# A change to a kernel

A Trainium2 kernel in raw Bass. Each change is traced through the code before it is run; then its result is given, and at the end why.

## The inputs

From the reference program:

~~~python
D_MODEL = 1024
BATCH = 1
SEQ = 512
DEPTH = 1
DEC_BATCH = 8
DEC_SEQ = 4
PAST_LEN = 4096
PAGE_SIZE = 128
N_HEADS_A = 4
D_A = D_MODEL
HEAD_DIM = D_A // N_HEADS_A
CHUNK = 64
D_B = D_MODEL
CONV_WIDTH = 3
N_KEYS = 128
N_EXPERTS = N_KEYS * N_KEYS
N_RHEADS = 8
D_KEY = 256
D_HALF = D_KEY // 2
TOPK = 16
TOKEN_BLOCK = 128
EPS = 1e-6
IN_COLS = 4 * D_A + 2 * N_HEADS_A + 3 * D_B + 2 * D_MODEL
kernel_name = "hybrid_mlstm_shortconv_peer_step"
_drawn_inputs = setup_inputs
def setup_inputs(seed: int = 0) -> dict:
    key = jax.random.key(seed)
    ks = jax.random.split(key, 24)
    f32 = jnp.float32
    nrm = lambda k, shp, sc: jax.random.normal(k, shp, f32) * sc
    return {
        "x_prompt": nrm(ks[0], (BATCH, SEQ, D_MODEL), 1.0),
        "x_sample": nrm(ks[1], (DEC_BATCH, DEC_SEQ, D_MODEL), 1.0),
        "state_mlstm_C": nrm(ks[2], (DEPTH, DEC_BATCH, N_HEADS_A, HEAD_DIM, HEAD_DIM), HEAD_DIM ** -0.5),
        "state_mlstm_n": nrm(ks[3], (DEPTH, DEC_BATCH, N_HEADS_A, HEAD_DIM), 0.1),
        "state_mlstm_m": nrm(ks[4], (DEPTH, DEC_BATCH, N_HEADS_A), 1.0),
        "state_conv": nrm(ks[5], (DEPTH, DEC_BATCH, CONV_WIDTH - 1, D_B), 1.0),
        "norm_mix": 1.0 + nrm(ks[6], (DEPTH, D_MODEL), 0.05),
        "w_in": nrm(ks[7], (DEPTH, D_MODEL, IN_COLS), D_MODEL ** -0.5),
        "b_if": jnp.concatenate([nrm(ks[8], (DEPTH, N_HEADS_A), 0.1),
                                 3.0 + nrm(ks[9], (DEPTH, N_HEADS_A), 0.5)], axis=-1),
        "head_norm": 1.0 + nrm(ks[10], (DEPTH, N_HEADS_A, HEAD_DIM), 0.05),
        "w_out_a": nrm(ks[11], (DEPTH, D_A, D_MODEL), D_A ** -0.5),
        "w_out_b": nrm(ks[12], (DEPTH, D_B, D_MODEL), D_B ** -0.5),
        "conv_w": nrm(ks[13], (DEPTH, CONV_WIDTH, D_B), CONV_WIDTH ** -0.5),
        "w_o": nrm(ks[14], (DEPTH, D_MODEL, D_MODEL), D_MODEL ** -0.5),
        "norm_ffn": 1.0 + nrm(ks[15], (DEPTH, D_MODEL), 0.05),
        "w_query": nrm(ks[16], (DEPTH, D_MODEL, N_RHEADS * D_KEY), D_MODEL ** -0.5),
        "sub_keys1": nrm(ks[17], (DEPTH, N_RHEADS, N_KEYS, D_HALF), D_HALF ** -0.5),
        "sub_keys2": nrm(ks[18], (DEPTH, N_RHEADS, N_KEYS, D_HALF), D_HALF ** -0.5),
        "expert_u": nrm(ks[19], (DEPTH, N_EXPERTS, D_MODEL), D_MODEL ** -0.5),
        "expert_v": nrm(ks[20], (DEPTH, N_EXPERTS, D_MODEL), N_RHEADS ** -0.5),
        "norm_final": 1.0 + nrm(ks[21], (D_MODEL,), 0.05),
    }
def setup_inputs(seed=0):
    import zlib
    import numpy as np
    out = dict(_drawn_inputs(seed))
    spreads = {}
    factors = {}
    for name, (base, spread) in spreads.items():
        noise = np.random.default_rng([zlib.crc32(name.encode()), seed]).standard_normal(out[name].shape)
        drawn = base * np.exp(spread * noise) if base else spread * noise
        out[name] = __import__('jax').numpy.asarray(drawn.astype(out[name].dtype))
    for name, factor in factors.items():
        out[name] = (out[name] * factor).astype(out[name].dtype)
    return out
~~~

## The kernel

This version passes the check below. Parts that the changes do not touch are left out, as marked.

~~~python
from contextlib import ExitStack
import concourse.bass as bass
from concourse import mybir
F32 = mybir.dt.float32
F32R = mybir.dt.float32r
BF16 = mybir.dt.bfloat16
U32 = mybir.dt.uint32
ALU = mybir.AluOpType
ACT = mybir.ActivationFunctionType
AX_X = mybir.AxisListType.X
P = 128
D = 1024
KT = D // P
SEQ = 512
NSEQ, DSEQ = 8, 4
NSAM = NSEQ * DSEQ
NTOK = SEQ + NSAM
HALF = NTOK // 2
H = 4
DH = D // H
HT = DH // P
SB = SEQ // P
NB = SB + 1
RH = 8
NKEY = 128
TOPK = 16
EPS = 1e-6
NEG = -3.0e38
CHUNKS = NKEY
RING = 4
T_Q, T_K, T_V, T_GB, T_GA, T_CONV = (KT * n for n in range(6))
T_WB, T_O, T_WA, T_WO, T_WQ = (T_CONV + KT * n for n in range(3, 8))
T_U = T_WQ + 2 * RH
T_VV = T_U + CHUNKS
T_END = T_VV + CHUNKS
AHEAD = RING - 1
NG = 128
NX = 32
ND = NTOK - NG - NX
B_START = (0, P, 2 * P, ND + NX, ND)
B_SIZE = (P, P, P, NG, NX)
B_GATHER, B_EXTRA = 3, 4
B_DENSE = (0, 1, 2)
ROUTED = (B_GATHER,) + B_DENSE + (B_EXTRA,)
SLOTS = RH * TOPK
FOLD = P // NX
XSLOTS = SLOTS // FOLD
DOTS = SLOTS + XSLOTS
FETCHES = 2 * DOTS
AREA = 64
CAND = AREA + 4 * (TOPK - 4)
UNIT = 4
GROUPS = 12
GTOK = ND // GROUPS
UPG = GTOK // UNIT
PAIR = 2 * UNIT
PAIRS = ND // PAIR
U1 = 44
SPAN = 5
T_L = T_U + U1
SPREAD_TILES = (3, 10, 18, 26, 34)
EXP_TILES = (6, 13, 21, 29, 37)
TURN_TILES = (17, 25, 33)
ROUTE_DOTS = 4
FETCH_TILES = (9, 17, 25, 33)
GRING = 4
ARING = 2
GSET = 8
OH = 3
BANKS_FREED = (4, 5, 6, 7, 1, 3, 0, 2)
UNITS_PER_TILE = 2
assert ND % (GROUPS * PAIR) == 0 and PAIRS % (SPAN - 1) == 0 and U1 + PAIRS // (SPAN - 1) * SPAN < CHUNKS
assert NSEQ == UNITS_PER_TILE * RING and H * RING == 2 * KT and T_U % RING == 0 and T_L % RING == 0
def pair_of(t):
    g, r = divmod(t - U1, SPAN)
    n = g * (SPAN - 1) + r
    return n if g >= 0 and r < SPAN - 1 and n < PAIRS else None
def rows_of():
    n, out, last = ROUTE_DOTS * len(FETCH_TILES), {}, None
    for t in range(U1 - AHEAD, CHUNKS - 1):
        if last is not None and t < last + 3:
            continue
        m = 1 if t % 4 == 0 else 2
        if n < DOTS:
            m = min(m, DOTS - n)
        out[t] = (n, n + m)
        n += m
        if n == DOTS:
            last = t
    return out, last, n
OUTS = {
# ... lines 92 to 95 left out
def build(nc, x, urows, vrows, wtiles, wgate, keysT, c0T, n0T, m0, conv0, vecs, bif, outs):
    ctx = ExitStack()
    with ctx:
        def sem(name):
            return ctx.enter_context(nc.semaphore(name))
        A = KT * NTOK * 4
        base = (nc.sbuf_base + 63) // 64 * 64
        at = {"p": base}
        def put(name, shape, dt=F32, offset=None):
            size = 2 if dt is BF16 else 4
            for s in shape[1:]:
                size *= s
            if offset is None:
                offset = at["p"]
                at["p"] += (size + 31) // 32 * 32
            return nc.alloc_sbuf_tensor_at(name, list(shape), dt, offset=offset)
# ... lines 112 to 123 left out
        G_MIX, G_HEAD, G_CONV, G_FFN, G_FINAL = 0, 1, 2, 5, 6
# ... lines 125 to 138 left out
        R = [R0 + k * A for k in range(8)]
        T0 = R0 + 8 * A
        TSIZE = nc.sbuf_usable_end - T0
        L0 = R[7] + 2 * D * 4
        def act_buf(name, k, dt=F32):
            return put(name, [P, KT, 2, HALF], dt, R[k])
        def flat(t):
            return t[:, :, :, :].rearrange("p k a b -> p k (a b)")
        X = act_buf("x_in", 0)
        H_hi, H_lo = act_buf("h_hi", 1, F32R), act_buf("h_lo", 2, F32R)
        Q, K = act_buf("q", 3), act_buf("k", 4)
        VT = act_buf("v_feature", 0)
        HN = act_buf("hn", 0)
# ... lines 152 to 154 left out
        k_sam = put("k_sam", [P, D], F32, R[7])
        v_sam = put("v_sam", [P, D], F32, R[7] + D * 4)
        S_hi, S_lo = act_buf("s_hi", 3, F32R), act_buf("s_lo", 4, F32R)
        SG = put("sg", [P, 2 * KT, 2, HALF], F32, R[5])
        M1 = SG
        M_hi = act_buf("m_hi", 7, F32R)
        M_lo = H_hi
        X_again = act_buf("x_again", 2)
        X2 = act_buf("x2", 0)
        sq_ffn, sq_final = act_buf("sq_ffn", 3), act_buf("sq_final", 1)
        rs = put("rs", [P, 2, HALF], F32, T0 + 2 * 2176)
        ht = [put(f"ht{n}", [P, 2, HALF], F32, T0 + (3 + n) * 2176) for n in range(2)]
        wg_raw = put("wg_raw", [P, KT, P], F32, T0 + 5 * 2176)
        wg_hi = put("wg_hi", [P, KT, P], F32R, R[4])
        wg_lo = put("wg_lo", [P, KT, P], F32R, R[4] + 4096)
        XG_hi, XG_lo = act_buf("xg_hi", 5, F32R), act_buf("xg_lo", 6, F32R)
        sq_mix = act_buf("sq_mix", 1)
        GB = R[5]
        grow = [put(f"grow{n}", [64, NTOK], F32, GB + n * 2176) for n in range(12)]
        M_row = put("m_stab", [H, NTOK], F32, T0)
        E_row = put("e_row", [H, NTOK], F32, T0 + 2176)
        W = [put(f"w_sc{n}", [P, SB * SEQ - P * (SB * (SB - 1) // 2)], F32, T0 + 4352 + n * 5120)
# ... lines 177 to 181 left out
        STR = 4
# ... lines 183 to 190 left out
        ROWS = [slice(n * NSAM, (n + 1) * NSAM) for n in range(3)]
# ... lines 192 to 209 left out
        E0 = R[3]
# ... lines 211 to 217 left out
        G_st = [put(f"g_st{n}", [P, NKEY, GTOK], F32, E0 + n * NKEY * GTOK * 4) for n in range(2)]
        e0 = E0 + 51200
        spare = E0 + 2 * NKEY * GTOK * 4
        erow = [put(f"erow{n}", [P, D], F32, e0 + n * 4096) for n in range(GRING)]
        e0 += GRING * 4096
        h_tok = put("h_tok", [P, D], F32, e0)
        y_tok = put("y_tok", [P, D], F32, e0)
        e0 += 4096
        A_ring = [put(f"a_ring{n}", [P, ND], F32, e0 + n * ND * 4) for n in range(ARING)]
        e0 += ARING * ND * 4
        ht_x = put("ht_x", [P, KT, P], F32, e0)
        i21T = put("i21T", [P, 2, ND], F32, e0)
        gT = put("gT", [P, ND], F32, e0 + 2 * ND * 4)
        e0 += 3 * ND * 4
        h_x = put("h_x", [P, D], F32, e0)
        y_x = put("y_x", [P, D], F32, e0)
        e0 += 4096
        oh_at = (e0, e0 + 8192, spare)
        O2A1 = [put(f"o2a1_{n}", [P, 2, PAIR, NKEY], F32, oh_at[n]) for n in range(OH)]
        O2 = [t[:, 0, :, :] for t in O2A1]
        A1 = [t[:, 1, :, :] for t in O2A1]
        P_lo = [put(f"p_lo{n}", [P, 2, ND], F32R, e0 + n * 2 * ND * 4) for n in range(2)]
# ... lines 240 to 253 left out
        e0 += 1536
        x_idx = put("x_idx", [P, XSLOTS], U32, e0)
        x_gate = put("x_gate", [P, XSLOTS], F32, e0 + 128)
        x_act = put("x_act", [P, XSLOTS], F32, e0 + 256)
        unfold = put("unfold", [P, NX], F32, e0 + 384)
        place16 = put("place16", [P, TOPK, TOPK], BF16, e0 + 512)
        assert e0 + 1024 <= nc.sbuf_usable_end, (e0 + 1024, nc.sbuf_usable_end)
        first, last = GROUPS % 2, (GROUPS - 1) % 2
        pa_at = E0 + first * NKEY * GTOK * 4
        PA = [put(f"pa{n}", [P, 2, ND], F32, pa_at + n * 2 * ND * 4) for n in range(2)]
        PG = [put(f"pg{n}", [P, GROUPS, GSET * GTOK], F32, (E0 + last * NKEY * GTOK * 4, spare)[n]) for n in range(2)]
        P_hi = [put(f"p_hi{n}", [P, 2, ND], F32R, pa_at + (4 + 2 * n) * ND * 4) for n in range(2)]
        assert 8 * ND <= NKEY * GTOK and GSET * ND <= NKEY * GTOK and spare + GSET * ND * 4 <= E0 + 51200
        assert TSIZE >= 15 * 1024, TSIZE
        A_dram = nc.dram_tensor("a_scratch", (CHUNKS // 2, P, 2, ND), F32).ap()
        G_dram = nc.dram_tensor("g_scratch", (GROUPS, P, NKEY, GTOK), F32).ap()
        pair = [ctx.enter_context(nc.psum_tensor(f"pair{n}", [P, 1024], F32)) for n in range(4)]
        pv = [t[:, :].rearrange("p (a b) -> p a b", a=2)[:, :, 0:HALF] for t in pair]
        def bank(n):
            return pair[n // 2][:, 512 * (n % 2):512 * (n % 2) + 512]
        x_in = [sem(f"x_loaded{k}") for k in range(KT)]
        vec_in, consts_in = sem("vec_loaded"), sem("consts_loaded")
        xh_made, xl_made, rs_made = sem("xh_made"), sem("xl_made"), sem("rs_made")
        wg_in = sem("gate_weights_loaded")
# ... lines 278 to 281 left out
        tile_done = sem("tile_done")
        out_used = sem("out_used")
        masks_step, masks_made = sem("masks_step"), sem("masks_made")
        sq_made, sq_used, ssq_done, std_made = sem("sq_made"), sem("sq_used"), sem("ssq_done"), sem("std_made")
# ... lines 286 to 316 left out
        sm_arg, sm_exp, choice_made = sem("softmax_arg"), sem("softmax_exp"), sem("choice_made")
        ct_done, ct_used = sem("choice_turned"), sem("choice_kept")
        htok_done, idx_made = sem("h_turned"), sem("row_indices_made")
        rows_in = [sem(f"rows_in{n}") for n in range(GRING)]
        rows_used, row_gelu = sem("rows_used"), sem("row_gelu")
        onehot_made, onehot_gated = sem("onehot_made"), sem("onehot_gated")
        g_done, g_used = sem("gate_units_done"), sem("gate_units_used")
        g_stored = [sem(f"g_stored{n}") for n in range(2)]
        a_stored = [sem(f"a_stored{n}") for n in range(ARING)]
        pa_in = [sem(f"pa_in{n}") for n in range(2)]
        pg_in = [sem(f"pg_in{n}") for n in range(2)]
        p_made, p_hi_made, p_lo_made = sem("p_made"), sem("p_hi_made"), sem("p_lo_made")
        down_done, y_used, yt_done = sem("down_done"), sem("y_used"), sem("y_turned")
        y_made, stored = sem("y_made"), sem("stored")
        def wait_lo(eng, t):
            if t < T_L:
                eng.wait_ge(lo_made, t + 1)
            else:
                eng.wait_ge(lo2_made, t - T_L + 1)
        block = ctx.enter_context(nc.Block())
        @block.sync
        def _(sp):
            sp.dma_start(vec[:, :, :], vecs).then_inc(vec_in, 16)
            def load_x(k):
                sp.dma_start(flat(X)[:, k, :], x[:, k, :]).then_inc(x_in[k], 16)
            def load_tile(group, r):
                sp.dma_start(w_raw[r][:, :, :], wtiles[group * RING + r]).then_inc(raw_in[r], 16)
            def load_tiles(first, last):
                with sp.Fori(first, last) as i:
                    for r in range(RING):
                        sp.wait_ge(lo_made, i * RING + (r - RING + 1))
                        load_tile(i, r)
# ... lines 349 to 363 left out
            def load_c0(i, u):
                sp.dma_start(c0_ring[u % STR][:, :, :], c0T[i * NSEQ + u]).then_inc(c0_in[u % STR], 16)
            def states(i, last):
                for r in range(RING):
                    sp.wait_ge(lo_made, i * RING + (T_GB + r + 1))
                    load_tile(i + (T_GB // RING + 1), r)
                    for u in range(UNITS_PER_TILE * r, UNITS_PER_TILE * (r + 1)):
                        sp.wait_ge(cn_made, i * NSEQ + (u + 3))
                        sp.dma_start(outs["o_cs"][i * NSEQ + u], cn_ring[u % STR][:, :, :]).then_inc(cn_stored[u % STR], 16)
                        if not last or u + STR < NSEQ:
                            load_c0(i, u + STR)
# ... lines 375 to 382 left out
            load_tiles((T_WA + RING) // RING, (T_WO + RING) // RING)
            sp.wait_ge(t_lo, KT * 3)
            sp.dma_start(keys_sb[:, :, :], keysT).then_inc(keys_in, 16)
            load_tiles((T_WO + RING) // RING, (T_L + RING) // RING)
            def load_late(t):
                wait_lo(sp, t - RING)
                sp.dma_start(w_raw[t % RING][:, :, :], wtiles[t]).then_inc(raw_in[t % RING], 16)
            for t in range(T_L + RING, T_VV):
                load_late(t)
            def load_a(i):
                for c in (2 * i, 2 * i + 1):
                    sp.wait_ge(a_stored[c % ARING], 16 * (c // ARING + 1))
                sp.dma_start(PA[i % 2][:, :, :], A_dram[i]).then_inc(pa_in[i % 2], 16)
            def load_g(k):
                sp.dma_start(PG[k % 2][:, :, :],
                             G_dram[:, :, GSET * k:GSET * (k + 1), :].rearrange("g p c t -> p g (c t)")).then_inc(pg_in[k % 2], 16)
            sp.wait_ge(g_stored[first], 16 * (GROUPS // 2))
            for i in range(2):
                load_a(i)
                load_late(T_VV + 2 * i)
                if i == 0:
                    sp.wait_ge(g_stored[last], 16 * ((GROUPS + 1) // 2))
                    load_g(0)
                load_late(T_VV + 2 * i + 1)
            for i in range(2, CHUNKS // 2):
                load_late(T_VV + 2 * i)
                sp.wait_ge(p_lo_made, i - 1)
                load_a(i)
                load_late(T_VV + 2 * i + 1)
                if 2 * i % GSET == GSET - 2 and 2 * i + 2 < CHUNKS:
                    sp.wait_ge(p_made, i + 1 - GSET // 2)
                    load_g(2 * i // GSET + 1)
            n_out = 0
            for name, src, ready, count in (
                ("o_np", np_sb[:, :], n_used, H), ("o_mp", mp_sb[:, :], rows_made, 1),
                ("o_ms", ms_sb[:, :], rows_made, 1), ("o_ns", ns_sb[:, :, :], sam_hn, 1),
                ("o_convp", convp_sb[:, :, :], t_lo, KT), ("o_convs", convs_sb[:, :, :, :], t_lo, KT),
            ):
                sp.wait_ge(ready, count)
                sp.dma_start(outs[name], src).then_inc(stored, 16)
                n_out += 1
# ... lines 424 to 460 left out
            def low_part(i, r):
                pool.wait_ge(hi_made, i * RING + (r + 1))
                nc.gpsimd.tensor_tensor(w_lo[r % RING][:, :, :], w_raw[r % RING][:, :, :],
                                        w_hi[r % RING][:, :, :].bitcast(F32), ALU.subtract).then_inc(lo_made, 1)
# ... lines 465 to 467 left out
            def fetch(n):
                if n >= GRING:
                    pool.wait_ge(rows_used, n - GRING + 1)
                table, s = (urows, n) if n < DOTS else (vrows, n - DOTS)
                if n == SLOTS:
                    pool.wait_ge(idx_made, 2)
                column = row_idx[:, s:s + 1] if s < SLOTS else x_idx[:, s - SLOTS:s - SLOTS + 1]
                pool.indirect_dma_start(out=erow[n % GRING][:, :], out_offset=None, in_=table[:, :],
                                        in_offset=bass.IndirectOffsetOnAxis(ap=column, axis=0)
                                        ).then_inc(rows_in[n % GRING], 16)
# ... lines 478 to 488 left out
        def _(pe):
            def project(i, t, hi, lo, before=None, after=None):
# ... lines 491 to 493 left out
                for k in range(KT):
# ... lines 495 to 502 left out
                    if k == KT - 1:
                        mm.then_inc(tile_done, 1)
                    if after is not None:
                        after(k)
            def project_all(t0, n, hi, lo, ready=None):
                if ready is not None:
                    for r in range(RING):
                        project(0, t0 + r, hi, lo, before=lambda k: r == 0 and pe.wait_ge(ready[0], ready[1] + k + 1))
                with pe.Fori(0 if ready is None else 1, n // RING) as i:
                    for r in range(RING):
                        project(i, t0 + r, hi, lo)
            def sum_squares(base, out, part, order=range(KT)):
                for n, k in enumerate(order):
                    pe.wait_ge(sq_made, base + n + 1)
                    for a in range(2):
                        mm = nc.tensor.matmul(out[:, 512 * a:512 * a + HALF], ones[:, :], part(k)[:, a, :],
                                              start=(n == 0), stop=(n == KT - 1))
                    mm.then_inc(sq_used, 1)
# ... lines 521 to 547 left out
            for n, (src, b, q) in enumerate(units):
                if n >= 4:
                    m = (n - 4) // 2 + 1
                    pe.wait_ge(tr_v_used if src else tr_k_used, m)
                rows = P if b < SB else NSAM
                for j in range(4):
# ... lines 554 to 559 left out
            def stabiliser(h):
                mm = nc.tensor.matmul(bank(3), sel[0:H, h, :], M_row[:, 0:SEQ], start=True, stop=True)
                mm.then_inc(m_done, 1)
            def head_scores(h):
                for s in range(SB):
                    n = SEQ - s * P
                    dst = bank(off[s] // 512)[:, off[s] % 512:off[s] % 512 + n]
                    for k in range(HT):
                        mm = nc.tensor.matmul(dst, flat(K)[:, h * HT + k, s * P:s * P + P],
                                              flat(Q)[:, h * HT + k, s * P:SEQ], start=(k == 0), stop=(k == HT - 1))
                mm.then_inc(s_done, 1)
# ... lines 571 to 666 left out
                    def after(k):
                        u, rest = divmod(k + 1, KT // UNITS_PER_TILE)
                        if rest == 0:
                            state_unit(i, UNITS_PER_TILE * r + u - 1)
# ... lines 671 to 687 left out
            def scores(i, j):
                out = pair[2 + j % 2]
                pe.wait_ge(out_used, i * RING + (T_WQ + j + 3))
                pe.wait_ge(sc_used, i * RING + (j + 1))
                for b in range(NB):
                    n, at0 = B_SIZE[b], B_START[b]
                    mm = nc.tensor.matmul(out[0:n, b * P:(b + 1) * P],
                                          qT[j % 2][:, :, :].rearrange("p a b -> p (a b)")[:, at0:at0 + n],
                                          keys_sb[:, i * RING + j, :], start=True, stop=True)
                mm.then_inc(sc_done, 1)
# ... lines 698 to 718 left out
            def gate_unit(n):
                pe.wait_ge(onehot_gated, n + 1)
                if n >= 4:
                    pe.wait_ge(g_used, n - 3)
                for q in range(UNIT):
                    j = UNIT * (n % 2) + q
                    mm = nc.tensor.matmul(bank(4 + n % 4)[:, q * NKEY:(q + 1) * NKEY], O2[n // 2 % OH][:, j, :],
                                          A1[n // 2 % OH][:, j, :], start=True, stop=True)
                mm.then_inc(g_done, 1)
            def turn_choice(m):
                b = B_DENSE[m]
                n = B_SIZE[b]
                pe.wait_ge(choice_made, m + 1)
                pe.wait_ge(ct_used, m + 1)
                for j, name in enumerate(("e1", "e2", "gate")):
                    mm = nc.tensor.transpose(bank(1)[:, j * P:j * P + n],
                                             small[f"{name}_{m % 2}"][0:n, :, :].rearrange("p h k -> p (h k)"), ident[0:n, 0:n])
                mm.then_inc(ct_done, 1)
# ... lines 737 to 783 left out
        def _(act):
            links = [0]
            def link(ins):
                links[0] += 1
                ins.then_inc(act_chain, 1)
                act.wait_ge(act_chain, links[0])
            def weights_hi(i, t):
                r = t % RING
                act.wait_ge(raw_in[r], i * 16 + 16 * (t // RING + 1))
                if t >= RING or not isinstance(i, int):
                    act.wait_ge(tile_done, i * RING + (t - RING + 1))
                nc.scalar.activation(w_hi[r][:, :, :], w_raw[r][:, :, :], ACT.Copy).then_inc(hi_made, 1)
            def tile_phase(t0, n, step):
                with act.Fori(0, n // RING) as i:
                    for r in range(RING):
                        weights_hi(i, t0 + r + AHEAD)
                        step(i, t0, r)
            def wait_tile(i, t):
                act.wait_ge(tile_done, i * RING + (t + 1))
                act.wait_ge(out_used, i * RING + (t + 2))
            def squares(src, order, ready, out):
                for k in order:
                    act.wait_ge(*ready(k))
                    nc.scalar.activation(out[:, k, :, :], src[:, k, :, :], ACT.Square).then_inc(sq_made, 1)
            def std(base, p):
                act.wait_ge(sq_used, base + KT)
                act.wait_ge(masks_made, 2)
                nc.scalar.activation(rs[:, :, :], pv[p], ACT.Sqrt, bias=eps_col[:, 0:1],
                                     scale=1.0 / D).then_inc(std_made, 1)
            def high_parts(base, ks=range(KT)):
                for k in ks:
                    act.wait_ge(ht_made, base + k + 1)
                    if base:
                        tokens = ht[k % 2][:, :, :].rearrange("p a b -> p (a b)")
                        nc.scalar.activation(ht_g[:, k, :], tokens[:, ND + NX:NTOK], ACT.Copy)
                        nc.scalar.activation(ht_x[:, k, :].rearrange("p (s t) -> p s t", s=FOLD),
                                             tokens[:, ND:ND + NX].unsqueeze(1).broadcast_to([P, FOLD, NX]), ACT.Copy)
                    nc.scalar.activation(H_hi[:, k, :, :], ht[k % 2][:, :, :], ACT.Copy).then_inc(hh_made, 1)
            act.wait_ge(vec_in, 16)
            for k in range(KT):
# ... lines 824 to 833 left out
            for t in range(T_Q, T_K):
                weights_hi(0, t + AHEAD)
                high_parts(0, range(3 * (t - 1), min(KT, 3 * t)) if t else ())
                if t == 4:
                    act.wait_ge(wg_in, 16)
                    nc.scalar.activation(wg_hi[:, :, :], wg_raw[:, :, :], ACT.Copy).then_inc(wg_hi_made, 1)
            for t in range(T_K, T_V):
                weights_hi(0, t + AHEAD)
# ... lines 842 to 846 left out
                wait_tile(0, t)
                nc.scalar.activation(K[:, t - T_K, :, :], pv[t % 2], ACT.Copy, scale=float(DH) ** -0.5).then_inc(out_used, 1)
                if t == T_K + 3:
                    act.wait_ge(row_args, 3)
# ... lines 851 to 856 left out
            for n in range(2 * NB):
# ... lines 858 to 861 left out
                nc.scalar.activation(dst[:, q * 512:(q + 1) * 512], bank(4 + (2 * n) % 4)[0:rows, :],
                                     ACT.Copy).then_inc(tr_k_used, 1)
            def decays(h):
                w_off = 0
                for s in range(SB):
                    n = SEQ - s * P
                    act.wait_ge(w_arg, SB * h + s + 1)
                    nc.scalar.activation(W[h % 2][:, w_off:w_off + n], W[h % 2][:, w_off:w_off + n], ACT.Exp,
                                         scale=-1.0).then_inc(w_exp, 1)
                    w_off += n
            decays(0)
            for h in range(H):
# ... lines 874 to 888 left out
                nc.scalar.activation(C_out[:, :, :], bank(4).rearrange("p (k v) -> p k v", k=HT),
                                     ACT.Copy).then_inc(cout_made, 1)
                act.wait_ge(cout_made, h + 1)
                act.dma_start(outs["o_cp"][h], C_out[:, :, :]).then_inc(cout_stored, 16)
# ... lines 893 to 897 left out
            nc.scalar.activation(alpha_s[:, :, :], bank(1)[:, 0:P].rearrange("p (h t) -> p h t", h=H),
                                 ACT.Copy).then_inc(sam_al, 1)
            for rows in ROWS[0:2]:
                nc.scalar.activation(k3[rows, :], k_sam[0:NSAM, :], ACT.Copy).then_inc(kv_hi, 1)
            act.wait_ge(sam_arg, 1)
            nc.scalar.activation(Ws[:, :, :], Ws[:, :, :], ACT.Exp, scale=-1.0).then_inc(sam_exp, 1)
            act.wait_ge(vd_made, 1)
            for rows in ROWS[0:3:2]:
                nc.scalar.activation(v3[rows, :], vd[:, :], ACT.Copy).then_inc(kv_hi, 1)
            def step_sigmoid(i, t0, r):
                wait_tile(i, t0 + r)
                nc.scalar.activation(SG[:, i * RING + r, :, :], pv[r % 2], ACT.Sigmoid).then_inc(out_used, 1)
# ... lines 910 to 919 left out
            with act.Fori(0, 2) as i:
                for m in range(4):
                    for q in range(3):
                        t = 3 * m + q
                        weights_hi(3 * i, T_CONV + t + AHEAD)
                        if q == 0:
                            wait_tile(3 * i, T_CONV + t)
                            act.wait_ge(cc_used, i * 4 + (m + 1))
                            nc.scalar.activation(cc_t[:, :, :], pv[t % 2], ACT.Copy).then_inc(out_used, 1)
                        if q == 2:
                            act.wait_ge(t_made, i * 4 + (m + 1))
                            nc.scalar.activation(S_hi[:, i * 4 + m, :, :], tmp[m % 2][:, :, :],
                                                 ACT.Copy).then_inc(t_hi, 1)
            tile_phase(T_WB, KT, lambda i, t0, r: None)
            act.wait_ge(t_lo, KT)
            def step_o(i, t0, r):
                wait_tile(i, t0 + r)
                nc.scalar.activation(so_t[r % 2][:, :, :], pv[r % 2], ACT.Sigmoid).then_inc(out_used, 1)
                act.wait_ge(t_made, i * RING + (KT + r + 1))
                nc.scalar.activation(S_hi[:, i * RING + r, :, :], tmp[r % 2][:, :, :], ACT.Copy).then_inc(t_hi, 1)
            tile_phase(T_O, KT, step_o)
            def step_merge(i, t0, r):
                act.wait_ge(t_made, i * RING + (2 * KT + r + 1))
                nc.scalar.activation(M_hi[:, i * RING + r, :, :], tmp[r % 2][:, :, :], ACT.Copy).then_inc(t_hi, 1)
            tile_phase(T_WA, KT, step_merge)
            def step_square(i, t0, r):
                act.wait_ge(out_used, i * RING + (t0 + r + 3))
                nc.scalar.activation(sq_ffn[:, i * RING + r, :, :], X2[:, i * RING + r, :, :],
                                     ACT.Square).then_inc(sq_made, 1)
# ... lines 949 to 951 left out
            def step_query(i, t0, r):
                wait_tile(i, t0 + r)
                act.wait_ge(sc_done, i * RING + (r + 1))
                nc.scalar.activation(qT[r % 2][:, :, :], pv[r % 2], ACT.Copy).then_inc(out_used, 1)
                if r:
                    keep_scores(i, r - 1)
                else:
                    keep_scores_before(i)
            def keep_scores(i, r):
                act.wait_ge(sc_done, i * RING + (r + 3))
                at = pair[2 + r % 2]
                nc.scalar.activation(S_all[:, 0:B_GATHER, i * RING + r, :],
                                     at[:, 0:B_GATHER * P].rearrange("p (b k) -> p b k", k=NKEY), ACT.Copy)
                for b in range(B_GATHER, NB):
                    n = B_SIZE[b]
                    ins = nc.scalar.activation(S_all[0:n, b, i * RING + r, :], at[0:n, b * P:(b + 1) * P], ACT.Copy)
                ins.then_inc(sc_used, 1)
            def keep_scores_before(i):
                if not isinstance(i, int):
                    keep_scores(i, -1)
# ... lines 972 to 979 left out
            def spread_indices(k):
                n = B_SIZE[ROUTED[k]]
                act.wait_ge(ind_made, k + 1)
                nc.scalar.activation(ind_x[0:n, :, :, :], small["indf"][0:n, :, :].unsqueeze(3)
                                     .broadcast_to([n, 2 * RH, TOPK, TOPK]), ACT.Copy).then_inc(ind_spread, 1)
            def softmax_exp(k):
                n = B_SIZE[ROUTED[k]]
                gate = row_gate[0:NG, :] if k == 0 else small[f"gate_{(k - 1) % 2}"][0:n, :, :]
                act.wait_ge(sm_arg, k + 1)
                nc.scalar.activation(gate, gate, ACT.Exp).then_inc(sm_exp, 1)
            def keep_unit(n):
                act.wait_ge(g_done, n + 1)
                g, col = n // UPG, UNIT * (n % UPG)
                if g >= 2 and col == 0:
                    act.wait_ge(g_stored[g % 2], 16 * (g // 2))
                nc.scalar.activation(G_st[g % 2][:, :, col:col + UNIT], bank(4 + n % 4).rearrange("p (q k) -> p k q", q=UNIT),
                                     ACT.Copy).then_inc(g_used, 1)
                if n % UPG == UPG - 1:
                    act.wait_ge(g_used, n + 1)
                    act.dma_start(G_dram[g], G_st[g % 2][:, :, :]).then_inc(g_stored[g % 2], 16)
            def gate_onehots(m):
                act.wait_ge(onehot_made, m + 1)
                for q in range(PAIR):
                    t = PAIR * m + q
                    ins = nc.scalar.activation(A1[m % OH][:, q, :], A1[m % OH][:, q, :], ACT.Copy, scale=gT[:, t:t + 1])
                    if q % UNIT == UNIT - 1:
                        ins.then_inc(onehot_gated, 1)
            def expert_act(c):
                t = T_U + c
                act.wait_ge(tile_done, t + 1)
                if c >= ARING:
                    act.wait_ge(a_stored[c % ARING], 16 * (c // ARING))
                nc.scalar.activation(A_ring[c % ARING][:, :], pair[t % 2][:, 0:ND], ACT.Gelu).then_inc(out_used, 1)
                act.wait_ge(out_used, t + 3)
                act.dma_start(A_dram[c // 2][:, c % 2, :], A_ring[c % ARING][:, :]).then_inc(a_stored[c % ARING], 16)
            def product_hi(i):
                act.wait_ge(p_made, i + 1)
                if i >= 2:
                    act.wait_ge(down_done, 2 * i - 2)
                nc.scalar.activation(P_hi[i % 2][:, :, :], PA[i % 2][:, :, :], ACT.Copy).then_inc(p_hi_made, 1)
            last_dot = rows_of()[1]
            for c in range(CHUNKS):
                two = pair_of(c)
                weights_hi(0, T_U + c + AHEAD)
                if c in SPREAD_TILES:
                    spread_indices(SPREAD_TILES.index(c))
                if c in EXP_TILES:
                    softmax_exp(EXP_TILES.index(c))
                if pair_of(c + 1) is not None:
                    gate_onehots(pair_of(c + 1))
                if c == last_dot + 2:
                    act.wait_ge(rows_used, DOTS)
                    nc.scalar.activation(row_act[:, :], row_act[:, :], ACT.Gelu)
                    nc.scalar.activation(x_act[:, :], x_act[:, :], ACT.Gelu).then_inc(row_gelu, 1)
                if two is not None:
                    keep_unit(2 * two)
# ... lines 1036 to 1040 left out
            for c in range(CHUNKS):
                t = T_VV + c + AHEAD
                if t < T_END:
# ... lines 1044 to 1046 left out
                    else:
                        act.wait_ge(tile_done, T_VV)
                    nc.scalar.activation(w_hi[t % RING][:, :, :], w_raw[t % RING][:, :, :], ACT.Copy).then_inc(hi_made, 1)
                if c % 2 == 0 and c + 2 < CHUNKS:
                    product_hi(c // 2 + 1)
# ... lines 1052 to 1054 left out
        def _(dve):
            links = [0]
            def link(ins):
                links[0] += 1
                ins.then_inc(dve_chain, 1)
                dve.wait_ge(dve_chain, links[0])
            def inverse(base):
                dve.wait_ge(std_made, base // KT + 1)
                link(nc.vector.reciprocal(rs[:, :, :], rs[:, :, :]))
            def split_low(base, k):
                dve.wait_ge(hh_made, base + k + 1)
                nc.vector.tensor_tensor(H_lo[:, k, :, :], ht[k % 2][:, :, :], H_hi[:, k, :, :].bitcast(F32),
                                        ALU.subtract).then_inc(hl_made, 1)
            def split(src, gain, base, k):
                if k >= 2:
                    dve.wait_ge(hl_made, base + k - 1)
                nc.vector.scalar_tensor_tensor(out=ht[k % 2][:, :, :], in0=src[:, k, :, :], scalar=vec[:, gain, k:k + 1],
                                               in1=rs[:, :, :], op0=ALU.mult, op1=ALU.mult).then_inc(ht_made, 1)
                if k:
                    split_low(base, k - 1)
                if k == KT - 1:
                    split_low(base, k)
# ... lines 1077 to 1084 left out
            for t in range(T_Q, T_K):
                dve.wait_ge(tile_done, t + 1)
                nc.vector.tensor_tensor(Q[:, t, :, :], pv[t % 2], rs[:, :, :], ALU.mult).then_inc(out_used, 1)
                for k in range(3 * (t - 1), min(KT, 3 * t)) if t else ():
# ... lines 1089 to 1095 left out
            F = slice(32, 32 + H)
            HS = slice(0, H)
# ... lines 1098 to 1114 left out
            def sam(t, j):
                return t[HS, SEQ:NTOK].rearrange("p (b j) -> p b j", j=DSEQ)[:, :, j]
# ... lines 1117 to 1139 left out
            def tile_phase(t0, n, step):
                with dve.Fori(0, n // RING) as i:
                    for r in range(RING):
                        dve.wait_ge(tile_done, i * RING + (t0 + r + 1))
                        step(i, r)
            dve.wait_ge(cols_done, 1)
# ... lines 1146 to 1150 left out
            def keep_v(i, r):
                dve.wait_ge(out_used, i * RING + (T_V + r + 2))
                nc.vector.tensor_copy(VT[:, i * RING + r, :, :], pv[r % 2]).then_inc(out_used, 1)
# ... lines 1154 to 1209 left out
            def heads(ap):
                return ap.rearrange("p (h t) -> p h t", h=H)
# ... lines 1212 to 1279 left out
            def low(i, j, n, lo, hi, dst, count):
                dve.wait_ge(t_hi, count)
                nc.vector.tensor_tensor(lo[:, dst, :, :], tmp[n][:, :, :], hi[:, dst, :, :].bitcast(F32),
                                        ALU.subtract).then_inc(t_lo, 1)
                dve.wait_ge(t_lo, count)
# ... lines 1285 to 1290 left out
                    def clink(ins):
                        k0[0] += 1
                        ins.then_inc(dve_chain, 1)
                        dve.wait_ge(dve_chain, i * (4 * conv_steps) + (conv_base + k0[0]))
# ... lines 1295 to 1324 left out
            def step_ha(i, r):
                j = i * RING + r
                dve.wait_ge(out_used, i * RING + (T_O + r + 3))
                nc.vector.tensor_tensor(tmp[r % 2][:, :, :], so_t[r % 2][:, :, :], HN[:, j, :, :],
                                        ALU.mult).then_inc(t_made, 1)
                low(i, j, r % 2, S_lo, S_hi, j, i * RING + (KT + r + 1))
            tile_phase(T_O, KT, step_ha)
            def step_merge(i, r):
                j = i * RING + r
                nc.vector.tensor_tensor(tmp[r % 2][:, :, :], pv[r % 2], SG[:, i * RING + (KT + r), :, :], ALU.mult).then_inc(out_used, 1)
                dve.wait_ge(out_used, i * RING + (T_WA + r + 3))
                nc.vector.tensor_tensor(tmp[r % 2][:, :, :], tmp[r % 2][:, :, :], M1[:, j, :, :],
                                        ALU.add).then_inc(t_made, 1)
                low(i, j, r % 2, M_lo, M_hi, j, i * RING + (2 * KT + r + 1))
# ... lines 1339 to 1438 left out
                def folded(t, q):
                    return t[q * NX:(q + 1) * NX, :].rearrange("p (h k) -> p h k", k=TOPK)
# ... lines 1441 to 1457 left out
            def keep_choice(m):
                b = B_DENSE[m]
                n = B_SIZE[b]
                cols = slice(B_START[b], B_START[b] + n)
                dve.wait_ge(ct_done, m + 1)
                nc.vector.tensor_copy(i21T[:, 1, cols], bank(1)[:, 0:n])
                nc.vector.tensor_copy(i21T[:, 0, cols], bank(1)[:, P:P + n])
                nc.vector.tensor_copy(gT[:, cols], bank(1)[:, 2 * P:2 * P + n]).then_inc(ct_used, 1)
            def dot(n):
                g = erow[n % GRING]
                dve.wait_ge(rows_in[n % GRING], 16 * (n // GRING + 1))
                h, act_of = (h_tok, row_act[:, n:n + 1]) if n < SLOTS else (h_x, x_act[:, n - SLOTS:n - SLOTS + 1])
                nc.vector.tensor_tensor_reduce(out=g[:, :], in0=g[:, :], in1=h[:, :], scale=1.0, scalar=0.0, op0=ALU.mult,
                                               op1=ALU.add, accum_out=act_of).then_inc(rows_used, 1)
            def low_part(t):
                r = t % RING
                dve.wait_ge(hi_made, t + 1)
                nc.vector.tensor_tensor(w_lo[r][:, :, :], w_raw[r][:, :, :], w_hi[r][:, :, :].bitcast(F32),
                                        ALU.subtract).then_inc(lo2_made, 1)
            def onehots(m):
                if m >= OH:
                    dve.wait_ge(g_done, 2 * (m - OH) + 2)
                wide = [P, 2, PAIR, NKEY]
                nc.vector.tensor_tensor(O2A1[m % OH][:, :, :, :], iota[:, :].unsqueeze(1).unsqueeze(1).broadcast_to(wide),
                                        i21T[:, :, PAIR * m:PAIR * (m + 1)].unsqueeze(3).broadcast_to(wide),
                                        ALU.is_equal).then_inc(onehot_made, 1)
# ... lines 1484 to 1491 left out
            def begin_rows():
                dve.wait_ge(row_gelu, 1)
                dve.wait_ge(rows_used, DOTS)
                nc.vector.memset(y_tok[:, :], 0.0)
                nc.vector.memset(y_x[:, :], 0.0)
                nc.vector.tensor_tensor(x_gate[:, :], x_gate[:, :], x_act[:, :], ALU.mult)
                link(nc.vector.tensor_tensor(row_gate[:, :], row_gate[:, :], row_act[:, :], ALU.mult))
            def add_row(n):
                if n == DOTS:
                    begin_rows()
                g, v = erow[n % GRING], n - DOTS
                y, weight = (y_tok, row_gate[:, v:v + 1]) if v < SLOTS else (y_x, x_gate[:, v - SLOTS:v - SLOTS + 1])
                dve.wait_ge(rows_in[n % GRING], 16 * (n // GRING + 1))
                dve.wait_ge(rows_used, n)
                nc.vector.scalar_tensor_tensor(out=y[:, :], in0=g[:, :], scalar=weight, in1=y[:, :], op0=ALU.mult,
                                               op1=ALU.add).then_inc(rows_used, 1)
            def gated(i):
                k, j = divmod(2 * i, GSET)
                dve.wait_ge(pa_in[i % 2], 16 * (i // 2 + 1))
                dve.wait_ge(pg_in[k % 2], 16 * (k // 2 + 1))
                by_group = PA[i % 2][:, :, :].rearrange("p q (g t) -> p q g t", g=GROUPS)
                gates = PG[k % 2][:, :, j * GTOK:(j + 2) * GTOK].rearrange("p g (q t) -> p q g t", q=2)
                nc.vector.tensor_tensor(by_group, by_group, gates, ALU.mult).then_inc(p_made, 1)
            def gated_lo(i):
                dve.wait_ge(p_hi_made, i + 1)
                nc.vector.tensor_tensor(P_lo[i % 2][:, :, :], PA[i % 2][:, :, :], P_hi[i % 2][:, :, :].bitcast(F32),
                                        ALU.subtract).then_inc(p_lo_made, 1)
            rows, _, early = rows_of()
            for t in range(U1 - AHEAD, CHUNKS):
                low_part(T_U + t + AHEAD)
                if pair_of(t + 2) is not None:
                    onehots(pair_of(t + 2))
                for n in range(*rows.get(t, (0, 0))):
                    if n < DOTS:
                        dot(n)
# ... lines 1527 to 1543 left out
            for n, d in enumerate(BANKS_FREED):
                dve.wait_ge(down_done, CHUNKS + n)
                nc.vector.tensor_tensor(flat(X2)[:, d, 0:ND], bank(d)[:, 0:ND], flat(X2)[:, d, 0:ND],
                                        ALU.add).then_inc(y_used, 1)
                if n == KT // 2 - 1:
                    for j, q in enumerate((1, 0)):
                        dve.wait_ge(yt_done, j + 1)
                        nc.vector.tensor_tensor(flat(X2)[:, 4 * q:4 * q + 4, ND + NX:NTOK],
                                                bank(4 + j)[:, 0:4 * NG].rearrange("p (k t) -> p k t", t=NG),
                                                flat(X2)[:, 4 * q:4 * q + 4, ND + NX:NTOK], ALU.add).then_inc(y_used, 1)
                    dve.wait_ge(yt_done, 3)
                    nc.vector.tensor_tensor(flat(X2)[:, :, ND:ND + NX], bank(6)[:, 0:KT * NX].rearrange("p (k t) -> p k t", t=NX),
                                            flat(X2)[:, :, ND:ND + NX], ALU.add).then_inc(y_used, 1)
            inverse(2 * KT)
            for k in BANKS_FREED:
                nc.vector.scalar_tensor_tensor(out=X2[:, k, :, :], in0=X2[:, k, :, :], scalar=vec[:, G_FINAL, k:k + 1],
                                               in1=rs[:, :, :], op0=ALU.mult, op1=ALU.mult).then_inc(y_made, 1)
def kernel(**inputs):
# ... lines 1562 to 1565 left out
    def tiles(w):
        return w.reshape(KT, P, -1, P).transpose(2, 1, 0, 3)
    def by_feature(v):
        return v.reshape(-1, KT, P).transpose(2, 0, 1)
# ... lines 1570 to 1602 left out
    ins = [nc.dram_tensor(f"in_{n}", t.shape, mybir.dt.from_np(t.dtype), kind="ExternalInput").ap()
           for n, t in arrays.items()]
    outs = {n: nc.dram_tensor(n, s, F32, kind="ExternalOutput").ap() for n, s in OUTS.items()}
# ... lines 1606 to 1620 left out
~~~

## The check

Each version is built for the chip and then run in the instruction-level simulator with its race detector on. The run must end, and the outputs must be finite and agree with the reference within bounds. A version can fail by a data race, a semaphore race, a deadlock, NaN or inf, wrong values, a read of memory that it has not written, or a refusal by the build. The simulator fills memory that was never written with NaN and refuses most reads of bytes that still belong to an earlier tile.

## Change 1, to the kernel above

~~~diff
--- before.py
+++ after.py
@@ -65,7 +65,9 @@
 FETCH_TILES = (9, 17, 25, 33)
 GRING = 4
 ARING = 2
-GSET = 8
+GSET = 16
+GPARTS = 4
+A_PAIRS = 48
 OH = 3
 BANKS_FREED = (4, 5, 6, 7, 1, 3, 0, 2)
 UNITS_PER_TILE = 2
@@ -161,7 +163,7 @@
         M_lo = H_hi
         X_again = act_buf("x_again", 2)
         X2 = act_buf("x2", 0)
-        sq_ffn, sq_final = act_buf("sq_ffn", 3), act_buf("sq_final", 1)
+        sq_ffn, sq_final = act_buf("sq_ffn", 3), act_buf("sq_final", 3)
         rs = put("rs", [P, 2, HALF], F32, T0 + 2 * 2176)
         ht = [put(f"ht{n}", [P, 2, HALF], F32, T0 + (3 + n) * 2176) for n in range(2)]
         wg_raw = put("wg_raw", [P, KT, P], F32, T0 + 5 * 2176)
@@ -224,6 +226,7 @@
         y_tok = put("y_tok", [P, D], F32, e0)
         e0 += 4096
         A_ring = [put(f"a_ring{n}", [P, ND], F32, e0 + n * ND * 4) for n in range(ARING)]
+        A_pair = [put(f"a_pair{n}", [P, 2, ND], F32, (e0, E0 + 45056)[n]) for n in range(2)]
         e0 += ARING * ND * 4
         ht_x = put("ht_x", [P, KT, P], F32, e0)
         i21T = put("i21T", [P, 2, ND], F32, e0)
@@ -260,12 +263,13 @@
         assert e0 + 1024 <= nc.sbuf_usable_end, (e0 + 1024, nc.sbuf_usable_end)
         first, last = GROUPS % 2, (GROUPS - 1) % 2
         pa_at = E0 + first * NKEY * GTOK * 4
-        PA = [put(f"pa{n}", [P, 2, ND], F32, pa_at + n * 2 * ND * 4) for n in range(2)]
-        PG = [put(f"pg{n}", [P, GROUPS, GSET * GTOK], F32, (E0 + last * NKEY * GTOK * 4, spare)[n]) for n in range(2)]
-        P_hi = [put(f"p_hi{n}", [P, 2, ND], F32R, pa_at + (4 + 2 * n) * ND * 4) for n in range(2)]
-        assert 8 * ND <= NKEY * GTOK and GSET * ND <= NKEY * GTOK and spare + GSET * ND * 4 <= E0 + 51200
+        assert (first, last) == (0, 1) and pa_at == E0
+        PA = [put(f"pa{n}", [P, 4, ND], F32, pa_at + n * 4 * ND * 4) for n in range(2)]
+        P_hi = [put(f"p_hi{n}", [P, 2, ND], F32R, (pa_at + 8 * ND * 4, R[1])[n]) for n in range(2)]
+        PG = [put(f"pg{n}", [P, GROUPS, GSET * GTOK], F32, (E0 + NKEY * GTOK * 4, R[1] + 2 * ND * 4)[n]) for n in range(2)]
+        assert 10 * ND <= NKEY * GTOK and NKEY * GTOK * 4 + GSET * ND * 4 <= 45056 and (GSET + 2) * ND * 4 <= 2 * A
         assert TSIZE >= 15 * 1024, TSIZE
-        A_dram = nc.dram_tensor("a_scratch", (CHUNKS // 2, P, 2, ND), F32).ap()
+        A_dram = nc.dram_tensor("a_scratch", (CHUNKS // 4, P, 4, ND), F32).ap()
         G_dram = nc.dram_tensor("g_scratch", (GROUPS, P, NKEY, GTOK), F32).ap()
         pair = [ctx.enter_context(nc.psum_tensor(f"pair{n}", [P, 1024], F32)) for n in range(4)]
         pv = [t[:, :].rearrange("p (a b) -> p a b", a=2)[:, :, 0:HALF] for t in pair]
@@ -323,11 +327,14 @@
         g_done, g_used = sem("gate_units_done"), sem("gate_units_used")
         g_stored = [sem(f"g_stored{n}") for n in range(2)]
         a_stored = [sem(f"a_stored{n}") for n in range(ARING)]
+        ap_stored = [sem(f"a_pair_stored{n}") for n in range(2)]
         pa_in = [sem(f"pa_in{n}") for n in range(2)]
         pg_in = [sem(f"pg_in{n}") for n in range(2)]
         p_made, p_hi_made, p_lo_made = sem("p_made"), sem("p_hi_made"), sem("p_lo_made")
         down_done, y_used, yt_done = sem("down_done"), sem("y_used"), sem("y_turned")
         y_made, stored = sem("y_made"), sem("stored")
+        def loaded(i):
+            return PA[i // 2 % 2][:, 2 * (i % 2):2 * (i % 2) + 2, :]
         def wait_lo(eng, t):
             if t < T_L:
                 eng.wait_ge(lo_made, t + 1)
@@ -389,29 +396,41 @@
                 sp.dma_start(w_raw[t % RING][:, :, :], wtiles[t]).then_inc(raw_in[t % RING], 16)
             for t in range(T_L + RING, T_VV):
                 load_late(t)
-            def load_a(i):
-                for c in (2 * i, 2 * i + 1):
-                    sp.wait_ge(a_stored[c % ARING], 16 * (c // ARING + 1))
-                sp.dma_start(PA[i % 2][:, :, :], A_dram[i]).then_inc(pa_in[i % 2], 16)
-            def load_g(k):
-                sp.dma_start(PG[k % 2][:, :, :],
-                             G_dram[:, :, GSET * k:GSET * (k + 1), :].rearrange("g p c t -> p g (c t)")).then_inc(pg_in[k % 2], 16)
+            def load_a(q):
+                if 4 * q < A_PAIRS:
+                    for r in range(ARING):
+                        sp.wait_ge(a_stored[r], 16 * (4 * q + 4) // ARING)
+                else:
+                    for r in range(2):
+                        sp.wait_ge(ap_stored[r], 16 * (q - A_PAIRS // 4 + 1))
+                sp.dma_start(PA[q % 2][:, :, :], A_dram[q]).then_inc(pa_in[q % 2], 16)
+            def load_g(k, part):
+                of = slice(part * GROUPS // GPARTS, (part + 1) * GROUPS // GPARTS)
+                sp.dma_start(PG[k % 2][:, of, :],
+                             G_dram[of, :, GSET * k:GSET * (k + 1), :].rearrange("g p c t -> p g (c t)")).then_inc(pg_in[k % 2], 16)
             sp.wait_ge(g_stored[first], 16 * (GROUPS // 2))
-            for i in range(2):
-                load_a(i)
-                load_late(T_VV + 2 * i)
-                if i == 0:
-                    sp.wait_ge(g_stored[last], 16 * ((GROUPS + 1) // 2))
-                    load_g(0)
-                load_late(T_VV + 2 * i + 1)
+            load_a(0)
+            load_late(T_VV)
+            sp.wait_ge(g_stored[last], 16 * ((GROUPS + 1) // 2))
+            for part in range(GPARTS):
+                load_g(0, part)
+            load_late(T_VV + 1)
+            load_a(1)
+            load_late(T_VV + 2)
+            load_late(T_VV + 3)
             for i in range(2, CHUNKS // 2):
                 load_late(T_VV + 2 * i)
-                sp.wait_ge(p_lo_made, i - 1)
-                load_a(i)
+                if i % 2 == 0 and i >= 4:
+                    sp.wait_ge(p_lo_made, i - 2)
+                    load_a(i // 2)
                 load_late(T_VV + 2 * i + 1)
-                if 2 * i % GSET == GSET - 2 and 2 * i + 2 < CHUNKS:
-                    sp.wait_ge(p_made, i + 1 - GSET // 2)
-                    load_g(2 * i // GSET + 1)
+                k, r = divmod(2 * i, GSET)
+                if r in (4, 8, 12, 14) and (k + 1) * GSET < CHUNKS:
+                    if k == 0:
+                        sp.wait_ge(tile_done, T_VV)
+                    else:
+                        sp.wait_ge(p_made, k * GSET // 2)
+                    load_g(k + 1, (4, 8, 12, 14).index(r))
             n_out = 0
             for name, src, ready, count in (
                 ("o_np", np_sb[:, :], n_used, H), ("o_mp", mp_sb[:, :], rows_made, 1),
@@ -1007,16 +1026,26 @@
             def expert_act(c):
                 t = T_U + c
                 act.wait_ge(tile_done, t + 1)
-                if c >= ARING:
+                m, half = divmod(c - A_PAIRS, 2)
+                if ARING <= c < A_PAIRS:
                     act.wait_ge(a_stored[c % ARING], 16 * (c // ARING))
-                nc.scalar.activation(A_ring[c % ARING][:, :], pair[t % 2][:, 0:ND], ACT.Gelu).then_inc(out_used, 1)
-                act.wait_ge(out_used, t + 3)
-                act.dma_start(A_dram[c // 2][:, c % 2, :], A_ring[c % ARING][:, :]).then_inc(a_stored[c % ARING], 16)
+                elif m == 0:
+                    act.wait_ge(a_stored[half], 16 * (A_PAIRS // ARING))
+                elif m >= 2 and half == 0:
+                    act.wait_ge(ap_stored[m % 2], 16 * (m // 2))
+                to = A_ring[c % ARING][:, :] if m < 0 else A_pair[m % 2][:, half, :]
+                nc.scalar.activation(to, pair[t % 2][:, 0:ND], ACT.Gelu).then_inc(out_used, 1)
+                if m < 0:
+                    act.wait_ge(out_used, t + 3)
+                    act.dma_start(A_dram[c // 4][:, c % 4, :], A_ring[c % ARING][:, :]).then_inc(a_stored[c % ARING], 16)
+                elif half:
+                    act.wait_ge(out_used, t + 3)
+                    act.dma_start(A_dram[c // 4][:, c % 4 - 1:c % 4 + 1, :], A_pair[m % 2][:, :, :]).then_inc(ap_stored[m % 2], 16)
             def product_hi(i):
                 act.wait_ge(p_made, i + 1)
                 if i >= 2:
                     act.wait_ge(down_done, 2 * i - 2)
-                nc.scalar.activation(P_hi[i % 2][:, :, :], PA[i % 2][:, :, :], ACT.Copy).then_inc(p_hi_made, 1)
+                nc.scalar.activation(P_hi[i % 2][:, :, :], loaded(i), ACT.Copy).then_inc(p_hi_made, 1)
             last_dot = rows_of()[1]
             for c in range(CHUNKS):
                 two = pair_of(c)
@@ -1507,14 +1536,14 @@
                                                op1=ALU.add).then_inc(rows_used, 1)
             def gated(i):
                 k, j = divmod(2 * i, GSET)
-                dve.wait_ge(pa_in[i % 2], 16 * (i // 2 + 1))
-                dve.wait_ge(pg_in[k % 2], 16 * (k // 2 + 1))
-                by_group = PA[i % 2][:, :, :].rearrange("p q (g t) -> p q g t", g=GROUPS)
+                dve.wait_ge(pa_in[i // 2 % 2], 16 * (i // 4 + 1))
+                dve.wait_ge(pg_in[k % 2], 16 * GPARTS * (k // 2 + 1))
+                by_group = loaded(i).rearrange("p q (g t) -> p q g t", g=GROUPS)
                 gates = PG[k % 2][:, :, j * GTOK:(j + 2) * GTOK].rearrange("p g (q t) -> p q g t", q=2)
                 nc.vector.tensor_tensor(by_group, by_group, gates, ALU.mult).then_inc(p_made, 1)
             def gated_lo(i):
                 dve.wait_ge(p_hi_made, i + 1)
-                nc.vector.tensor_tensor(P_lo[i % 2][:, :, :], PA[i % 2][:, :, :], P_hi[i % 2][:, :, :].bitcast(F32),
+                nc.vector.tensor_tensor(P_lo[i % 2][:, :, :], loaded(i), P_hi[i % 2][:, :, :].bitcast(F32),
                                         ALU.subtract).then_inc(p_lo_made, 1)
             rows, _, early = rows_of()
             for t in range(U1 - AHEAD, CHUNKS):
~~~

### Trace

1. Hunks in the diff's order.
 - Constants: GSET 8 to 16, new GPARTS=4, A_PAIRS=48.
 - `sq_final` moves from R[1] to R[3].
 - `A_pair[0]` is put on the A_ring bytes, `A_pair[1]` at E0+45056.
 - PA grows to four chunks, P_hi[1] and PG[1] move to R[1]/R[2], PG[0] to E0+16384, and A_dram becomes 32 blocks of four.
 - New semaphores `ap_stored`, new helper `loaded(i)`.
 - SP: `load_a(q)`, `load_g(k, part)` and new places for both.
 - ACT: `expert_act` stores pairs from chunk 48, and `product_hi` reads `loaded(i)`.
 - DVE: `gated` and `gated_lo` follow the new PA and PG layout.

2. Bytes. ND=384, so one chunk row is 1536 B; A=17408; G_st is 16384 B each. PA[0] is E0+0..6144, PA[1] ..12288, P_hi[0] ..15360, all inside G_st[0]. PG[0] is 12*512*4=24576 B, at E0+16384..40960, over G_st[1] and O2A1[2] (32768..40960). P_hi[1] is R[1]+0..3072 and PG[1] R[1]+3072..27648, below 34816. The asserts hold: 3840<=4096, 40960<=45056, 27648<=34816. A_pair[1] is E0+45056..48128, below erow at 51200. A_pair[0] is 3072 B, exactly A_ring[0] plus A_ring[1].

3. Does load_g(0) overwrite one-hots or G_st[1] still being read? It follows `sp.wait_ge(g_stored[last], 16 * ((GROUPS + 1) // 2))` = 96, six stores of groups 1,3,..,11. Group 11's store follows keep_unit(95), which waited for g_done 96, so PE has read every O2A1 slot. PA and P_hi[0] lie on G_st[0]; SP waited for g_stored[0]>=96 before load_a(0), and ACT reaches P_hi[0] only through pa_in and p_made. Both overlaps are ordered.

4. R[1] and R[2] hold H_hi and H_lo, the moving data of the U tiles until tile 239 (T_VV=240). Could PG[1] land early? Its first part is issued at i=2 (k=0, r=4) after `sp.wait_ge(tile_done, T_VV)`; the later parts follow on SP. Could P_hi[1]? product_hi(1) runs at c=0 of ACT's second loop, after the weight copy of T_VV+3. The printed else branch there waits `tile_done, T_VV`; its condition is left out, but that slot's previous tile is T_VV-1, whose completion is tile_done 240. The matmul carries that increment on its last k, so the H reads have ended.

5. sq_final now covers E0..E0+17408: PA, P_hi[0] and the first 1024 B of PG[0]. The final squares follow the drained banks. The first drain waits down_done 128, when chunk 127 may still be reading. Chunk 127 is i=63: P_hi[1] in R[1] and P_lo[1], neither inside sq_final. P_hi[0] was last read by chunk 125. PA was last read by gated_lo(63), needed before chunks 126/127. PG[0] last serves k=6. Left in R[1], sq_final would have covered P_hi[1]; the move removes that.

6. A stores. c=0,1: m=-24, no wait, A_ring. c=2: a_stored[0]>=16. c=47: a_stored[1]>=16*23. c=48: m=0, half 0 waits a_stored[0]>=384, all 24 stores; c=49 waits a_stored[1]>=384. Those free both halves. c=50: m=1, no wait, first use of A_pair[1]. c=52: m=2 waits ap_stored[0]>=16. c=126: m=39 waits ap_stored[1]>=16*19. The odd chunk's wait for out_used t+3 also covers the even chunk's earlier ACT write, so the pair DMA sees both. DRAM index: c=49 gives 0:2, c=51 gives 2:4, block 12.

7. What lies at E0+45056 before chunk 50? Lines 211-217, 240-253 and route are left out. From the printed lines, the old assert let PG[1] extend to E0+51200, and routing must have left this scratch area before one-hots and G_st are written, at t=42 and 44. ACT at chunk 50 has already waited for onehot_made, incremented by DVE after routing. No printed tensor overlaps these bytes; nothing more can be claimed.

8. load_a counts. q=0: a_stored[r]>=32, chunks 0..3, two per ring. q=11: 384. q=12: ap_stored[r]>=16, pairs m=0 and 1. q=31: 320, twenty stores each. One store per slot is in flight because ACT waits for the previous one, so no other increment can meet the wait. DVE waits pa_in[i//2%2] for 16*(i//4+1): i=0,1 take 16; i=4 takes 32 on slot 0; i=63 takes 256 on slot 1, q=31.

9. PA reuse. load_a(2) at i=4 waits p_lo_made 2: gated_lo(0) and (1) are finished, and each followed p_hi_made. For q in general 2q-2 covers both pairs of q-2. q=31 waits for 60, covering i=58,59. Product and low part use the same `loaded(i)`.

10. PG. The parts take groups 0:3, 3:6, 6:9, 9:12, each to separate bytes, four increments of 16. gated waits 64*(k//2+1), the full count, as the Trainium skill's DMA page asks (only the full count says that data landed). Reuse: k=1 loads PG[0] at i=10 after p_made>=8, so gated(0..7) have read it and had seen all 64. k=6 loads k=7 after p_made>=48, past gated(40..47) of k=5. k=7: 128<128 is false. Columns j*32..(j+2)*32 with j<=14 stay within 512.

11. Can SP block? load_late(T_VV+2i) waits for the low part four tiles back. load_a(q) needs pair 2q-3 while DVE next needs q at pair 2q. The last part of set k+1 goes out at i=8k+7, after load_late(T_VV+16k+15), which needs low part T_VV+16k+11; gated(8k+8) consumes it later. The T_VV wait at i=2 needs only tiles below T_VV, loaded long before. DVE's second loop is partly left out, but its low part runs three tiles ahead and no cycle appears. In the prologue load_a(1) needs only chunks 4..7.

12. Operands: `loaded(i)` is [P,2,ND], matching P_hi and P_lo; P_hi stays F32R in SBUF, written by an ACT Copy as before. DMA sources are contiguous 2 KiB runs, and partitions lie in dim 0.

13. Forecast: no fault follows from the printed lines. The riskiest new access is PG[1]/P_hi[1] over H_hi/H_lo, closed by the waits on `tile_done, T_VV`. The residual risk is an unseen occupant at E0+45056. The version should pass.

Verdict before the run: it passes the check (chance of passing: 88 in 100).

### Result

The version passed the check. It also gave the right result on a Trainium2 chip.

## Why change 1 passed

A near version failed with a data race:

~~~text
RaceCondition: Single-core race (core 0)
WRITE(sq_final_101) without proper synchronization with prior op READ(p_hi1_230) which is PE instruction #12603, but this WRITE is only synchronized with PE instructions through #12594.
Prior Instruction I-14190 :  PE Matmult out=[dt.float32@pair1_set:[[1024, 128], [1, 384]]] in=[dt.float32r@p_hi1_230_set+384:[[768, 128], [1, 384]], dt.float32r@w_lo3_60_set+256:[[1024, 128], [1, 128]]] start_tensor_calc=False stop_tensor_calc=True tile_size=(128, 128) tile_position=(0, 0)  update:S[down_done]++1
[cut]
~~~

From that version to this one:

~~~diff
--- before.py
+++ after.py
@@ -164,5 +164,5 @@
         X_again = act_buf("x_again", 2)
         X2 = act_buf("x2", 0)
-        sq_ffn, sq_final = act_buf("sq_ffn", 3), act_buf("sq_final", 1)
+        sq_ffn, sq_final = act_buf("sq_ffn", 3), act_buf("sq_final", 3)
         rs = put("rs", [P, 2, HALF], F32, T0 + 2 * 2176)
         ht = [put(f"ht{n}", [P, 2, HALF], F32, T0 + (3 + n) * 2176) for n in range(2)]
~~~

The change puts `P_hi[1]` at `R[1]`, where `sq_final` used to lie. The DVE drain starts at `down_done` 128 and frees banks one by one in `BANKS_FREED` order, so the ACT squares can start while PE is still on chunk 127. That chunk belongs to i=63, so it reads `P_hi[1]`.

The near version's message names this pair: a write of `sq_final` against a matmul reading `p_hi1` at element 384, the second chunk of the pair. Its output is column 0 of `pair1`, which is bank 2, the last entry of `BANKS_FREED`. The write was ordered only through PE instruction #12594, and the read is #12603.

The one differing line, `act_buf("sq_final", 3)`, removes the overlap. `sq_final` now covers E0 to E0+17408: PA, `P_hi[0]` (last read for chunk 125), and 1024 B of `PG[0]`, whose last set is k=6. Their reads end before the drain. In the kernel before the change both P_hi buffers lay in the G_st area, away from `R[1]`.

The rule is from the code and the message: a drained bank shows that its own matmuls ended, not that later matmuls released their shared operand. The square code's own waits are left out. Simulator and chip runs both passed.

The trace in hindsight. The forecast was right. Step 5 decided it, naming the overlap that the near run reports.

Step 1 is false in listing `PG[0]` as moved to E0+16384: with `last` equal to 1 it already began there, at `E0 + last * NKEY * GTOK * 4`. It only grows, from 12288 to 24576 B.

Step 7 is false in "No printed tensor overlaps these bytes": E0+45056 is R[5]+10240, inside `SG`/`M1`, `XG_hi` and `grow4` to `grow6`, all from earlier phases; `M1` is last read in the printed lines in the merge step, before T_U. Its claim that routing had left the area was a guess.

Step 12 is false in "DMA sources are contiguous 2 KiB runs": that is the PG load; a PA load reads 6144 B runs and a pair store 3072 B.

Steps 4, 5 and 11 partly rest on left-out lines: the branch condition, the squares and part of the DVE loop. The simulator pass settles the doubt over an occupant at E0+45056 for this program.

To carry over. When a change moves a matmul operand into another buffer's bytes, check every later writer of those bytes against the last matmul that reads the operand. In a bank-by-bank drain, the wait for an early bank does not cover the matmuls of later banks.
